# A change to a kernel

A Trainium2 kernel in Tile. Each change is traced through the code before it is run; then its result is given, and at the end why.

## The inputs

From the reference program:

~~~python
D_MODEL = 1024
BATCH = 1
SEQ = 1024
DEPTH = 1
PLE_DIM = 256
ATTN_HEADS = 8
ATTN_KV_HEADS = 2
ATTN_HEAD_DIM = 64
ATTN_GROUPS = ATTN_HEADS // ATTN_KV_HEADS
WINDOW = 128
ATTN_BLOCK = 128
ROPE_THETA = 10000.0
DN_HEADS = 4
DN_HEAD_DIM = 128
DN_CONV = 4
DN_CHUNK = 64
D_FF = 4 * D_MODEL
EPS = 1e-6
ATTN_Q = ATTN_HEADS * ATTN_HEAD_DIM
ATTN_KV = ATTN_KV_HEADS * ATTN_HEAD_DIM
DN_W = DN_HEADS * DN_HEAD_DIM
MIX_WIDTH = ATTN_Q + DN_W
SPLIT_SIZES = (ATTN_Q, ATTN_KV, ATTN_KV, DN_W, DN_W, DN_W, DN_W, DN_HEADS, DN_HEADS)
D_IN = sum(SPLIT_SIZES)
CONV_CH = 3 * DN_W
D_MIX = D_MODEL
POOL_WINDOWS = (2, 4, 8, 16)
POOL_GROUPS = len(POOL_WINDOWS)
POOL_CH = 64
POOL_WIDTH = POOL_GROUPS * POOL_CH
MAX_WIN = max(POOL_WINDOWS)
HGRN_WIDTH = D_MIX - POOL_WIDTH
HGRN_HEAD_DIM = 128
HGRN_HEADS = HGRN_WIDTH // HGRN_HEAD_DIM
CHUNK = 64
D_FF_2 = 4 * D_MODEL
RMS_EPS = 1e-5
IN_WIDTH = POOL_WIDTH + 4 * HGRN_WIDTH
_drawn_inputs = setup_inputs
def setup_inputs(seed=0):
    out = dict(first_inputs(seed))
    for name, value in second_inputs(seed + 1).items():
        if name != "x":
            out[name + "_2"] = value
    return out
def setup_inputs(seed=0):
    import zlib
    import numpy as np
    out = dict(_drawn_inputs(seed))
    spreads = {}
    factors = {'norm_mix': 3.431,
     'dn_norm': 5.731,
     'sinks': 64.0,
     'norm_mlp': 8.507,
     'norm_ple': 200.0,
     'p': 6.068,
     'w_ple_gate': 8.0,
     'w_ple_proj': 6.09}
    for name, (base, spread) in spreads.items():
        noise = np.random.default_rng([zlib.crc32(name.encode()), seed]).standard_normal(out[name].shape)
        drawn = base * np.exp(spread * noise) if base else spread * noise
        out[name] = __import__('jax').numpy.asarray(drawn.astype(out[name].dtype))
    for name, factor in factors.items():
        out[name] = (out[name] * factor).astype(out[name].dtype)
    return out
~~~

## The kernel

This version passes the check below. Parts that the changes do not touch are left out, as marked.

~~~python
import numpy as np
from contextlib import ExitStack
import concourse.bass as bass
import concourse.tile as tile
from concourse import mybir
from concourse._compat import with_exitstack
F32 = mybir.dt.float32
F32R = mybir.dt.float32r
I32 = mybir.dt.int32
ACTF = mybir.ActivationFunctionType
ALU = mybir.AluOpType
AX = mybir.AxisListType
S = 1024
D = 1024
KD = D // 128
H = 512
NC = S // 128
COLS = {}
_n = 0
for _name, _w in [
    ("norm_mix", 8), ("norm_mlp", 8), ("norm_ple", 8), ("norm_final", 8), ("norm_mix_2", 8),
    ("norm_mlp_2", 8), ("final_2", 8), ("conv", 48), ("dn_norm", 1), ("hgrn_g", 6), ("lb", 6),
    ("pool_scale", 2), ("a_log", 4), ("dt_bias", 4), ("sinks", 8), ("pool_inv", 2),
]:
    COLS[_name] = (_n, _n + _w)
    _n += _w
NSMALL = _n
CC = {}
_n = 0
for _name, _w in [
    ("ident", 128), ("ones", 128), ("triu", 128), ("slow", 128), ("perm", 128), ("masks", 7 * 128),
    ("amask", 256), ("sel", 8), ("pool_first", 32),
]:
    CC[_name] = (_n, _n + _w)
    _n += _w
NCONST = _n
TAPS = None
BK = {}
@with_exitstack
def block_kernel(ctx: ExitStack, tc: tile.TileContext, A):
    nc = tc.nc
    V, SC, G, PE = nc.vector, nc.scalar, nc.gpsimd, nc.tensor
    const = ctx.enter_context(tc.tile_pool(name="const", bufs=1))
    pt = ctx.enter_context(tc.tile_pool(name="pt", bufs=2))
    pw = ctx.enter_context(tc.tile_pool(name="pw", bufs=3))
    pu = ctx.enter_context(tc.tile_pool(name="pu", bufs=32))
    ph = ctx.enter_context(tc.tile_pool(name="ph", bufs=1))
    pd = ctx.enter_context(tc.tile_pool(name="pd", bufs=1))
    psm = ctx.enter_context(tc.tile_pool(name="psm", bufs=2, space=bass.MemoryType.PSUM))
    psx = ctx.enter_context(tc.tile_pool(name="psx", bufs=2, space=bass.MemoryType.PSUM))
    dram = ctx.enter_context(tc.tile_pool(name="dram", bufs=1, space=bass.MemoryType.DRAM))
    def tl(pool, tag, bufs, w=H, dt=F32):
        return pool.tile([128, w], dt, tag=tag, name=tag, bufs=bufs)
    def tt(tag):
        return tl(pt, tag, TBUFS[tag])
    def ty(i):
        return tl(ph, f"y{i}", NY[i])
    def tz():
        return tl(ph, "z", NZ)
    def tx():
        return tl(ph, "x", NX, H + 3)
    def td(role, lane, dt=F32):
        return tl(pd, f"{role}{lane}", 2 if role == "tmp" else 1, dt=dt)
    turn = [0, 0, 0]
    def nxt(i, n):
        turn[i] = (turn[i] + 1) % n
        return turn[i]
    def tr(dt=F32):
        i = nxt(0, 24)
        return td(ROLES[i // 3], i % 3, dt)
    def th(h, k):
        i = HTAGS[h][k]
        return tx()[:, 0:H] if i == "x" else tz() if i == "z" else ty(int(i))
    def tu():
        return pu.tile([128, H], F32R, tag="u", name="u")
    def mmps():
        return psm.tile([128, H], F32, tag="m", name="m")
    def axps(lane=None):
        lane = nxt(1, 3) if lane is None else lane
        return psx.tile([128, H], F32, tag=f"x{lane}", name=f"x{lane}")
    def sm(w, tag):
        return tl(pt, tag, 3, w)
    def tap(name, t):
        if TAPS is not None and name in TAPS:
            nc.sync.dma_start(out=TAPS[name], in_=t)
    smalls = const.tile([128, NSMALL], F32, name="smalls")
    nc.scalar.dma_start(out=smalls, in_=A["smalls"])
    consts = const.tile([128, NCONST], F32, name="consts")
    nc.scalar.dma_start(out=consts, in_=A["consts"])
    def small(name, i=0, n=1):
        a = COLS[name][0] + i
        return smalls[:, a:a + n]
    def cst(name):
        a, b = CC[name]
        return consts[:, a:b]
    ident, ones, triu, slow = cst("ident"), cst("ones"), cst("triu"), cst("slow")
    def mask(l):
        return cst("masks")[:, l * 128:(l + 1) * 128]
    def b4(ap, n=4):
        return ap.unsqueeze(1).to_broadcast([128, n, 128])
    def g4(t, n=4):
        return t.rearrange("p (a b) -> p a b", a=n)
    def col4(ap3):
        return ap3.to_broadcast([128, ap3.shape[1], 128])
    def odd(t, l, n=1):
        if n == 1:
            return t.rearrange("p (n x b) -> p n x b", x=2, b=1 << l)[:, :, 1]
        return t.rearrange("p (c n x b) -> p c n x b", c=n, x=2, b=1 << l)[:, :, :, 1]
    def odd4(ap, l):
        a = odd(ap, l)
        return a.unsqueeze(1).to_broadcast([128, 4] + list(a.shape[1:]))
    def half4(t, l):
        return t[:, 0:256].rearrange("p (c n b) -> p c n b", c=4, b=1 << l)
    def hs(h):
        return slice(h * H, (h + 1) * H)
    def cs(c):
        return slice(c * 128, (c + 1) * 128)
    def split(src, hi, lo, eng=V):
        SC.copy(hi, src)
        eng.tensor_tensor(lo, src, hi.bitcast(F32), ALU.subtract)
    def load_w(src):
        raw, hi, lo = tl(pw, "wr", 2, 1024), tl(pw, "wh", 3, 1024, F32R), tl(pw, "wl", 3, 1024, F32R)
        raw, hi, lo = [t[:, :src.shape[-1]] for t in (raw, hi, lo)]
        nc.sync.dma_start(out=raw, in_=src)
        split(raw, hi, lo)
        return hi, lo
    def acc(ps, w, off, x):
        whi, wlo = w
        for k, (xh, xl) in enumerate(x):
            s = slice(off + k * 128, off + (k + 1) * 128)
            PE.matmul(ps, whi[:, s], xh, start=(k == 0), stop=False)
            PE.matmul(ps, whi[:, s], xl, start=False, stop=False)
            PE.matmul(ps, wlo[:, s], xh, start=False, stop=(k == len(x) - 1))
    def rsqrt(v, r, a):
        V.tensor_scalar(r.bitcast(I32), v.bitcast(I32), 1, None, ALU.arith_shift_right)
        V.tensor_scalar(r.bitcast(I32), r.bitcast(I32), -1.0, float(0x5F3759DF), ALU.mult, ALU.add)
        for _ in range(3):
            V.tensor_tensor(a, r, r, ALU.mult)
            V.scalar_tensor_tensor(a, v, -0.5, a, ALU.mult, ALU.mult)
            V.scalar_tensor_tensor(r, a, 1.5, r, ALU.add, ALU.mult)
        return r
    def rms(x, eps):
        a = tt("ac")
        SC.activation(a, x[0], ACTF.Square)
        for k in range(1, KD):
            sq = tt("sq")
            SC.activation(sq, x[k], ACTF.Square)
            V.tensor_tensor(a, a, sq, ALU.add)
        ps = axps()
        for c in range(4):
            PE.matmul(ps[:, c:c + 1], a[:, cs(c)], ones[:, 0:1], start=True, stop=True)
        v, r, w = sm(4, "v4"), sm(4, "r4"), sm(4, "a4")
        V.tensor_scalar(v, ps[:, 0:4], 1.0 / D, eps, ALU.mult, ALU.add)
        rsqrt(v, r, w)
        d = tt("ac")
        V.tensor_tensor(g4(d), b4(ident), col4(r.unsqueeze(2)), ALU.mult)
        ps = axps()
        PE.matmul(ps, ones, d, start=True, stop=True)
        return ps
    def normed(x, gname, eps):
        r = rms(x, eps)
        u = []
        for k in range(KD):
            f = tt("f")
            V.scalar_tensor_tensor(f, x[k], small(gname, k), r, ALU.mult, ALU.mult)
            hi, lo = tu(), tu()
            split(f, hi, lo, G if k % 2 else V)
            u.append((hi, lo))
        return u
    def proj(u, srcs, evac, halves=(0, 1), head=0, tail=0, between=None, per=1):
        n = len(srcs)
        two = lambda a, b: [range(i, min(i + 2, b)) for i in range(a, b, 2)]
        steps = [(g, (h,)) for h in halves for g in two(0, head)]
        steps += [(g, halves) for g in two(head, n - tail)]
        steps += [(g, (h,)) for h in halves for g in two(n - tail, n)]
        for g, hv in steps:
            ws = [load_w(srcs[i]) for i in g]
            for h in hv:
                for i, w in zip(g, ws):
                    for m in range(per):
                        ps = mmps()
                        acc(ps, w, m * len(u[h]) * 128, u[h])
                        evac(i * per + m, h, ps)
                        yield
                if between is not None and h == 0 and g[-1] == n - 1:
                    between()
    def run(*tasks):
        for t in tasks:
            for _ in t:
                pass
    def weave(tasks, fill=None, rate=1.0):
        tasks, live, due = list(tasks), {}, 0.0
        while tasks or live:
            for lane in range(3):
                if lane not in live and tasks:
                    live[lane] = tasks.pop(0)(lane)
                    break
            for lane in list(live):
                if next(live[lane], "end") == "end":
                    del live[lane]
            due += rate
            while due >= 1:
                due -= 1
                if fill is not None:
                    next(fill, None)
        if fill is not None:
            run(fill)
    def mix_new(name):
        return {"d": dram.tile([D, S], F32, name=name), "u": {}, "done": set()}
    def mix_out(mix, i, h, f, direct):
        mix["done"].add((h, i))
        if direct:
            hi, lo = tu(), tu()
            split(f, hi, lo)
            mix["u"][h, i] = (hi, lo)
        else:
            nc.sync.dma_start(out=mix["d"][cs(i), hs(h)], in_=f)
    def mix_in(mix, h, rows):
        x = []
        for i in rows:
            if (h, i) not in mix["u"]:
                f = tt("f")
                nc.sync.dma_start(out=f, in_=mix["d"][cs(i), hs(h)])
                hi, lo = tu(), tu()
                split(f, hi, lo)
                mix["u"][h, i] = (hi, lo)
            x.append(mix["u"][h, i])
        return x
    def mixed(mix, h, rows):
        while not all((h, i) in mix["done"] for i in rows):
            yield
    def out_first(mix, rows, W, per, src, dst, *halves):
        n = [0]
        def ev(i, h, ps):
            n[0] += 1
            f = tt(("sq", "ac")[n[0] % 2])
            nc.sync.dma_start(out=f, in_=src[cs(i), hs(h)])
            V.tensor_tensor(f, ps, f, ALU.add)
            nc.sync.dma_start(out=dst[cs(i), hs(h)], in_=f)
        x = {}
        for h in halves:
            yield from mixed(mix, h, rows)
            x[h] = mix_in(mix, h, rows)
        yield from proj(x, W, ev, halves, per=per)
    def out_last(mix, rows, W, per, src, h):
        def ev(i, h, ps):
            x = th(h, i)
            nc.sync.dma_start(out=x, in_=src[cs(i), hs(h)])
            V.tensor_tensor(x, ps, x, ALU.add)
            hh[h][i] = x
        yield from mixed(mix, h, rows)
        yield from proj({h: mix_in(mix, h, rows)}, W, ev, (h,), per=per)
    def head_out(lane, new, o, eps, gcol, gate, mix, i, h, direct, row=None):
        sq = new()
        SC.activation(sq, o, ACTF.Square)
        v, r, a = sm(4, "hv"), sm(4, "hr"), sm(4, "ha")
        V.tensor_reduce(v, g4(sq), AX.X, ALU.add)
        if row is not None:
            V.tensor_tensor(v, v, row, ALU.mult)
            V.tensor_tensor(v, v, row, ALU.mult)
        V.tensor_scalar(v, v, 1.0 / 128, eps, ALU.mult, ALU.add)
        rsqrt(v, r, a)
        if row is not None:
            V.tensor_tensor(r, r, row, ALU.mult)
        G.tensor_tensor(g4(o), g4(o), col4(r.unsqueeze(2)), ALU.mult)
        yield
        ps = axps(lane)
        for c in range(4):
            PE.transpose(ps[:, cs(c)], o[:, cs(c)], ident)
        f = new()
        V.scalar_tensor_tensor(f, ps, gcol, gate, ALU.mult, ALU.mult)
        mix_out(mix, i, h, f, direct)
    class Normed(list):
        def __init__(self, gname, eps):
            self.f = lambda h: normed(hh[h], gname, eps)
        def __call__(self):
            self.append(self.f(len(self)))
    xs, hm = dram.tile([D, S], F32, name="xs"), dram.tile([D, S], F32, name="hm")
    hh = [[None] * KD, [None] * KD]
    mix = mix_new("mix1")
    u = []
    for h in range(2):
        x = []
        for k in range(KD):
            t = th(h, k)
            nc.sync.dma_start(out=t, in_=A["xT"][cs(k), hs(h)])
            x.append(t)
        u.append(normed(x, "norm_mix", 1e-6))
    rawba = td("tmp", 1)[:, 0:64]
    nc.scalar.dma_start(out=rawba, in_=A["w_ba"])
    wba = tl(pw, "wh", 3, 1024, F32R)
    V.memset(wba.bitcast(F32), 0.0)
    w3 = wba.rearrange("p (k c) -> p k c", k=KD)
    r3 = rawba.rearrange("p (k c) -> p k c", k=KD)
    SC.copy(w3[:, :, 0:8], r3)
    V.tensor_tensor(w3[:, :, 8:16], r3, w3[:, :, 0:8].bitcast(F32), ALU.subtract)
    baF = td("tmp", 0)
    baT = axps()
    for h in range(2):
        ps = mmps()
        for k in range(KD):
            PE.matmul(ps, wba[:, cs(k)], u[h][k][0], start=(k == 0), stop=False)
            PE.matmul(ps, wba[:, cs(k)], u[h][k][1], start=False, stop=(k == KD - 1))
        SC.copy(baF[0:16, :], ps[0:16, :])
        for c in range(4):
            o = (4 * h + c) * 8
            PE.matmul(baT[:, o:o + 8], baF[0:16, cs(c)], cst("sel")[0:16, :], start=True, stop=True)
    ba = const.tile([128, 64], F32, name="ba")
    V.tensor_copy(ba, baT[:, 0:64])
    ba3 = ba.rearrange("p (c x) -> p c x", c=NC)
    def c3(name, w=32):
        t = const.tile([128, w], F32, name=name)
        return t, t.rearrange("p (c x) -> p c x", x=4)
    beta, beta3 = c3("beta")
    tmp, tmp3 = c3("tmp")
    SC.activation(beta3, ba3[:, :, 0:4], ACTF.Sigmoid)
    xa, xa3 = c3("xa")
    V.tensor_tensor(xa3, ba3[:, :, 4:8], small("dt_bias", 0, 4).unsqueeze(1).to_broadcast([128, NC, 4]), ALU.add)
    ea = const.tile([128, 4], F32, name="ea")
    SC.activation(ea, small("a_log", 0, 4), ACTF.Exp)
    SC.activation(tmp, xa, ACTF.Abs)
    SC.activation(tmp, tmp, ACTF.Exp, scale=-1.0)
    zz, _ = c3("zz")
    V.tensor_scalar(zz, tmp, 2.0, None, ALU.add)
    V.reciprocal(zz, zz)
    V.tensor_tensor(zz, zz, tmp, ALU.mult)
    z2, _ = c3("z2")
    V.tensor_tensor(z2, zz, zz, ALU.mult)
    V.tensor_scalar(tmp, z2, 1.0 / 17, 1.0 / 15, ALU.mult, ALU.add)
    for i in (13, 11, 9, 7, 5, 3, 1):
        V.tensor_tensor(tmp, tmp, z2, ALU.mult)
        V.tensor_scalar(tmp, tmp, 1.0 / i, None, ALU.add)
    V.scalar_tensor_tensor(tmp, tmp, 2.0, zz, ALU.mult, ALU.mult)
    V.scalar_tensor_tensor(tmp, xa, 0.0, tmp, ALU.max, ALU.add)
    gg, gg3 = c3("gg")
    V.tensor_tensor(gg3, tmp3, ea.unsqueeze(1).to_broadcast([128, NC, 4]), ALU.mult)
    V.tensor_scalar(gg, gg, -1.0, None, ALU.mult)
    ps = axps()
    PE.matmul(ps[:, 0:32], triu, gg, start=True, stop=True)
    PE.matmul(ps[:, 32:64], slow, gg, start=True, stop=True)
    PE.matmul(ps[:, 64:96], ones, gg, start=True, stop=True)
    dec, dec3 = c3("dec", 96)
    SC.activation(dec, ps[:, 0:96], ACTF.Exp)
    eG3, ekd3, dl3 = dec3[:, 0:8], dec3[:, 8:16], dec3[:, 16:24]
    neg, neg3 = c3("neg")
    V.tensor_scalar(neg, dec[:, 0:32], -1.0, None, ALU.mult)
    tap("gg", gg)
    tap("beta", beta)
    def attn_in():
        cosT, sinT = [td("a", 0), td("a", 1)], [td("a", 2), td("b", 0)]
        for h in range(2):
            nc.scalar.dma_start(out=cosT[h], in_=A["cos"][:, hs(h)])
            nc.scalar.dma_start(out=sinT[h], in_=A["sin"][:, hs(h)])
        dst = [td(r, i) for r in "cdeg" for i in range(3)]
        dst = [dst[2 * i:2 * i + 2] for i in range(6)]
        def ev(i, h, ps):
            x = td("b", 1 + nxt(2, 2))
            SC.activation(x, ps, ACTF.Copy, scale=0.125 if i < 4 else 1.0)
            pp = axps()
            d = dst[i][h]
            if i < 5:
                PE.matmul(pp, cst("perm"), x, start=True, stop=True)
                t = tt("r")
                V.tensor_tensor(t, pp, sinT[h], ALU.mult)
                G.tensor_tensor(x, x, cosT[h], ALU.mult)
                G.tensor_tensor(d, x, t, ALU.add)
            else:
                for c in range(4):
                    PE.transpose(pp[:, cs(c)], x[:, cs(c)], ident)
                SC.copy(d, pp)
        return (dst[:4], dst[4], dst[5]), proj(u, [A["w_in"][16 + i] for i in range(6)], ev)
    def attn(lane, qr, kr, vT, n, kv):
        blocks = [n] if n == 0 else [n - 1, n]
        nb = len(blocks)
        w = nb * 128
        r = slice(kv * 64, kv * 64 + 64)
        am = cst("amask")[:, 256 - w:256].unsqueeze(1).to_broadcast([128, 2, w])
        po = axps(lane)
        for jj in range(2):
            ps = axps(lane)
            p3 = ps[:, :2 * w].rearrange("p (j k) -> p j k", j=2)
            for i in range(2):
                q = qr[2 * jj + i][n // 4][r, cs(n % 4)]
                if n % 4 == 0:
                    for b, m in enumerate(blocks):
                        PE.matmul(p3[:, i, cs(b)], q, kr[m // 4][r, cs(m % 4)], start=True, stop=True)
                else:
                    PE.matmul(p3[:, i], q, kr[n // 4][r, (n % 4 - 1) * 128:(n % 4 + 1) * 128], start=True, stop=True)
            e = td("ab"[jj], lane)
            e3 = e[:, :2 * w].rearrange("p (j k) -> p j k", j=2)
            V.tensor_tensor(e3, p3, am, ALU.add)
            yield
            m, nm, den, s2 = sm(2, "am"), sm(2, "an"), sm(2, "ad"), sm(2, "as")
            sk = small("sinks", kv * 4 + 2 * jj, 2)
            V.tensor_reduce(m, e3, AX.X, ALU.max)
            V.tensor_tensor(m, m, sk, ALU.max)
            V.tensor_scalar(nm, m, -1.0, None, ALU.mult)
            for i in range(2):
                SC.activation(e3[:, i], e3[:, i], ACTF.Exp, bias=nm[:, i:i + 1], accum_out=s2[:, i:i + 1])
            V.tensor_tensor(den, sk, m, ALU.subtract)
            SC.activation(den, den, ACTF.Exp)
            V.tensor_tensor(den, den, s2, ALU.add)
            V.reciprocal(den, den)
            for i in range(2):
                V.tensor_scalar(e3[:, i], e3[:, i], den[:, i:i + 1], None, ALU.mult)
            yield
            pp = axps(lane)
            for q in range(nb):
                for i in range(2):
                    PE.transpose(pp[:, cs(2 * q + i)], e3[:, i, cs(q)], ident)
            pT = td("tmp", lane)
            SC.copy(pT[:, :2 * w], pp[:, :2 * w])
            yield
            for q, m in enumerate(blocks):
                b = (m % 4) * 128 + kv * 64
                PE.matmul(po[r, jj * 256:jj * 256 + 256], vT[m // 4][:, b:b + 64],
                          pT[:, q * 256:q * 256 + 256], start=(q == 0), stop=(q == nb - 1))
        f = td("tmp", lane)
        SC.copy(f[r, :], po[r, :])
        mix["done"].update((n // 4, i) for i in range(4))
        nc.sync.dma_start(
            out=mix["d"][0:512, cs(n)].rearrange("(i q) t -> q i t", q=128)[r],
            in_=f[r, :].rearrange("p (i t) -> p i t", i=4),
        )
    tails = const.tile([128, 36], F32, name="tails")
    V.memset(tails, 0.0)
    def delta_in(j, h):
        y = []
        z = tz()
        def ev(i, h, ps):
            if i == 3:
                SC.activation(z, ps, ACTF.Sigmoid)
                V.tensor_tensor(z, ps, z, ALU.mult)
                return
            x = tx()
            tail = tails[:, (j * 3 + i) * 3:(j * 3 + i) * 3 + 3]
            SC.copy(x[:, 3:], ps)
            G.tensor_copy(x[:, 0:3], tail)
            if h == 0:
                G.tensor_copy(tail, x[:, H:])
            cw = lambda tp: small("conv", (i * 4 + j) * 4 + tp)
            t = ty(i)
            SC.activation(t, x[:, 3:], ACTF.Copy, scale=cw(3))
            for s in (1, 2, 3):
                V.scalar_tensor_tensor(t, x[:, 3 - s:3 - s + H], cw(3 - s), t, ALU.mult, ALU.add)
            r = tt("r")
            SC.activation(r, t, ACTF.Sigmoid)
            G.tensor_tensor(t, t, r, ALU.mult)
            y.append(t)
        return (y, z), proj(u, [A["w_in"][4 * j + i] for i in range(4)], ev, (h,))
    states = {}
    def delta(lane, j, h, y, z):
# ... lines 453 to 460 left out
        ps = axps(lane)
# ... lines 462 to 476 left out
        ps = axps(lane)
        PE.matmul(ps, slow, gt, start=True, stop=True)
# ... lines 479 to 482 left out
        ps = axps(lane)
        for c in range(4):
            PE.matmul(ps[:, cs(c)], kF[:, cs(c)], kF[:, cs(c)], start=True, stop=True)
        U = td("b", lane)
# ... lines 487 to 489 left out
        ps = axps(lane)
# ... lines 491 to 495 left out
        ps = axps(lane)
        for c in range(4):
            PE.transpose(ps[:, cs(c)], U[:, cs(c)], ident)
        L = td("c", lane)
        SC.copy(L, ps)
        X = td("d", lane)
# ... lines 502 to 504 left out
        for l in range(1, 7):
# ... lines 506 to 511 left out
            Y, T = td("a", lane), td("b", lane)
# ... lines 513 to 516 left out
            for c in range(4):
                PE.matmul(pz[:, c * 64:c * 64 + 64], T[:, cs(c)], Y[:, c * 64:c * 64 + 64], start=True, stop=True)
            V.tensor_tensor(odd(X, l, 4), odd(X, l, 4), half4(pz, l), ALU.subtract)
            yield
        ps = axps(lane)
        for c in range(4):
            PE.transpose(ps[:, cs(c)], kF[:, cs(c)], ident)
        nkg, kd = td("b", lane), td("a", lane)
        V.tensor_tensor(g4(nkg), g4(ps), col4(sl(neg3)), ALU.mult)
        V.tensor_tensor(g4(kd), g4(ps), col4(sl(ekd3)), ALU.mult)
        yield
        ps = axps(lane)
        for c in range(4):
            PE.transpose(ps[:, cs(c)], vF[:, cs(c)], ident)
        vr = td("tmp", lane)
        V.tensor_tensor(g4(vr), g4(ps), col4(kn.unsqueeze(2)), ALU.mult)
        ps = axps(lane)
        for c in range(4):
            PE.matmul(ps[:, cs(c)], nkg[:, cs(c)], X[:, cs(c)], start=True, stop=True)
        wT = td("c", lane)
        SC.copy(wT, ps)
        yield
        ps = axps(lane)
        for c in range(4):
            PE.matmul(ps[:, cs(c)], X[:, cs(c)], vr[:, cs(c)], start=True, stop=True)
        un = td("g", lane)
        V.tensor_tensor(g4(un), g4(ps), col4(bb.unsqueeze(2)), ALU.mult)
        st = states.get(j)
        c1 = 1 if st is None else 0
        pq = axps(lane)
        for c in range(4):
            yield
            if st is not None:
                PE.matmul(pq[:, cs(c)], qF[:, cs(c)], st, start=True, stop=True)
                pv = axps(lane)
                PE.matmul(pv[:, 0:128], wT[:, cs(c)], st, start=True, stop=True)
                V.scalar_tensor_tensor(un[:, cs(c)], pv[:, 0:128], bb[:, c:c + 1], un[:, cs(c)], ALU.mult, ALU.add)
            pk = axps(lane)
            PE.matmul(pk[:, 0:128], kd[:, cs(c)], un[:, cs(c)], start=True, stop=True)
            if st is None:
                st = tl(ph, f"S{j}", 1, 128)
                SC.copy(st, pk[:, 0:128])
            else:
                V.scalar_tensor_tensor(st, st, dl3[:, c0 + c, j:j + 1], pk[:, 0:128], ALU.mult, ALU.add)
        states[j] = st
        yield
        po = axps(lane)
        for c in range(4):
            PE.matmul(po[:, cs(c)], aT[:, cs(c)], un[:, cs(c)], start=True, stop=True)
        o = td("tmp", lane)
        if c1:
            SC.copy(o[:, 0:128], po[:, 0:128])
        r = slice(c1 * 128, H)
        V.tensor_tensor(g4(o[:, r], 4 - c1), g4(pq[:, r], 4 - c1), col4(eG3[:, c0 + c1:c0 + 4, j:j + 1]), ALU.mult)
        V.tensor_tensor(o[:, r], o[:, r], po[:, r], ALU.add)
        yield from head_out(lane, lambda: td("tmp", lane), o, 1e-6, small("dn_norm"), z, mix, 4 + j, h, h == 1 or j >= 2, qs)
    i_ = {}
    def delta_ins(*jh):
        for j, h in jh:
            x, t = delta_in(j, h)
            yield from t
            i_[j, h] = x
    def after(fill, key, make):
        def task(lane):
            while key not in i_:
                next(fill, None)
            yield from make(lane, *i_.pop(key))
        return task
    qkv, t = attn_in()
    run(t, delta_ins((0, 0)))
    weave([lambda lane, n=n, kv=kv: attn(lane, *qkv, n, kv) for n in range(NC) for kv in range(2)],
          delta_ins((1, 0), (2, 0)), RA)
    order = [(j, h) for h in range(2) for j in range(4)]
    un = Normed("norm_mlp", 1e-6)
    wa, wb = [[A["w_o"][4 * p + i] for i in range(4)] for p in range(2)]
    def fills():
        yield from delta_ins(*order[3:])
        yield from out_first(mix, range(4), wa, 2, A["xT"], hm, 0, 1)
        yield from out_last(mix, range(4, 8), wb, 2, hm, 0)
        un()
    fill = fills()
    weave([after(fill, jh, lambda lane, *x, jh=jh: delta(lane, *jh, *x)) for jh in order], fill, R1)
    run(out_last(mix, range(4, 8), wb, 2, hm, 1))
    un()
    def taph(name):
        for h in range(2):
            for k in range(KD):
                tap(f"{name}{h}{k}", hh[h][k])
    def mlp(u, up, dn, between, before=None):
        for g in range(8):
            hid = [[], []]
            def ev(i, h, ps):
                hi, lo = tr(F32R), tr(F32R)
                hid[h].append((hi, lo))
                r = tt("r")
                SC.activation(r, ps, ACTF.Relu)
                V.tensor_tensor(r, r, r, ALU.mult)
                split(r, hi, lo)
            run(proj(u, [up[4 * g + i] for i in range(4)], ev, head=UP_HEAD if g == 0 else 0))
            both = [((p,), (0, 1)) for p in range(2)]
            if g == 7 and before is not None:
                before()
            if g == 7:
                both = [((0, 1), (h,)) for h in range(2)]
            for ps_, hv in both:
                for p in ps_:
                    ws = [load_w(dn[4 * g + 2 * p + i]) for i in range(2)]
                    for h in hv:
                        for i in range(2):
# ... lines 626 to 635 left out
    def ple_in():
        def part(src):
            raw, hi, lo = ty(2), tr(F32R), tr(F32R)
            nc.sync.dma_start(out=raw, in_=src)
            split(raw, hi, lo)
            return hi, lo
        for h in range(2):
            pp_[h] += [part(A["pT"][cs(k), hs(h)]) for k in range(2)]
            wp.extend(part(A["w_proj"][2 * h + i]) for i in range(2))
    ug = Normed("norm_ple", 1e-6)
# ... lines 646 to 648 left out
    def ple_ev(i, h, ps):
        r = tt("r")
        SC.activation(r, ps, ACTF.Sigmoid)
        p2_ = axps()
        acc(p2_, wp[i // 2], (i % 2) * 256, pp_[h])
        V.tensor_tensor(r, r, p2_, ALU.mult)
        G.tensor_tensor(hh[h][i], hh[h][i], r, ALU.add)
    u = []
    def norms():
# ... lines 658 to 665 left out
        ps = axps()
# ... lines 667 to 674 left out
        R = []
# ... lines 676 to 692 left out
    gfm = const.tile([128, KD], F32, name="gfm")
# ... lines 694 to 697 left out
    lbs = const.tile([128, 6], F32, name="lbs")
    lbm = const.tile([128, 6], F32, name="lbm")
# ... lines 700 to 708 left out
    def pool_in():
        x = [[tr(), tr()], [tr(), tr()]]
        def ev(i, h, ps):
            SC.copy(x[i][h], ps)
        return x, proj(u, [A["w_in_2"][i] for i in range(2)], ev, head=2)
    def pool_mix(lane, x):
        def add(s, h, w, r=slice(0, 128)):
            o = ty(nxt(2, 3))
            (G if h else V).tensor_tensor(o[r, w:], s[h][r, w:], s[h][r, :H - w], ALU.add)
            if h:
                G.tensor_tensor(o[r, 0:w], s[1][r, 0:w], s[0][r, H - w:], ALU.add)
            else:
                G.tensor_copy(o[r, 0:w], s[0][r, 0:w])
            return o
# ... lines 723 to 744 left out
    def hgrn_in(j):
        t = [[tr() for _ in range(4)] + [tz()] for _ in range(2)]
        def ev(i, h, ps):
            q, f, k, vT, g = t[h]
            if i == 1:
                SC.activation(k, ps, ACTF.Sigmoid, scale=-1.0)
                SC.activation(f, ps, ACTF.Sigmoid)
                G.tensor_scalar(k, k, lbm[:, j:j + 1], None, ALU.mult)
                G.tensor_scalar(f, f, lbm[:, j:j + 1], lbs[:, j:j + 1], ALU.mult, ALU.add)
            elif i == 2:
                e = ty(0)
                SC.copy(e, ps)
                pp = axps()
                for c in range(4):
                    PE.transpose(pp[:, cs(c)], e[:, cs(c)], ident)
                SC.copy(vT, pp)
            else:
                d = g if i else q
                SC.activation(d, ps, ACTF.Sigmoid)
                V.tensor_tensor(d, ps, d, ALU.mult)
        return t, proj(u, [A["w_in_2"][2 + 4 * j + i] for i in range(4)], ev, head=IN2_HEAD if j == 0 else 0)
    states2 = {}
    def hgrn(lane, j, h, q, f, k, vT, g, direct):
        sc = tx()[:, 0:H]
        ps = axps(lane)
# ... lines 770 to 787 left out
        ps = axps(lane)
        for c in range(4):
            PE.transpose(ps[:, cs(c)], k[:, cs(c)], ident)
        kT = ty(lane)
        SC.copy(kT, ps)
        yield
        pk = axps(lane)
        for c in range(4):
            PE.matmul(pk[:, cs(c)], kT[:, cs(c)], vT[:, cs(c)], start=True, stop=True)
        states, st, S4 = [], states2.get(j), ty(lane)
        for c in range(4):
            states.append(st)
            new = S4[:, cs(c)]
            if st is None:
                V.tensor_copy(new, pk[:, cs(c)])
            else:
                V.scalar_tensor_tensor(new, st, f[:, c * 128 + 127:c * 128 + 128], pk[:, cs(c)], ALU.mult, ALU.add)
            st = new
# ... lines 806 to 808 left out
        for c in range(4):
            PE.matmul(po[:, cs(c)], sc[:, cs(c)], vT[:, cs(c)], start=True, stop=states[c] is None)
            if states[c] is not None:
                PE.matmul(po[:, cs(c)], q[:, cs(c)], states[c], start=False, stop=True)
        o = ty(lane)
        SC.copy(o, po)
        yield from head_out(lane, lambda: ty(lane), o, 1e-5, small("hgrn_g", j), g, mix, 2 + j, h, direct)
    i_ = {}
    def hgrn_ins(*js):
        for j in js:
            x, t = hgrn_in(j)
            yield from t
            for h in range(2):
                i_[j, h] = x[h]
    def pool_ins():
        x, t = pool_in()
        yield from t
        i_["pool"] = (x,)
    run(pool_ins(), hgrn_ins(0))
    un = Normed("norm_mlp_2", 1e-5)
    wa, wb = [A["w_out_2a"][i] for i in range(8)], [A["w_out_2b"][i] for i in range(2)]
    def fills2():
        yield from hgrn_ins(1, 2, 3, 4, 5)
        yield from out_first(mix, range(6), wa, 1, xs, hm, 0, 1)
    fill = fills2()
    tasks = [after(fill, (j, h), lambda lane, *x, j=j, h=h: hgrn(lane, j, h, *x, j >= 4)) for j in range(6) for h in range(2)]
    tasks.insert(POOL_AT, lambda lane: pool_mix(lane, *i_.pop("pool")))
    weave(tasks, fill, R5)
    run(out_last(mix, range(6, 8), wb, 4, hm, 0))
    un()
    run(out_last(mix, range(6, 8), wb, 4, hm, 1))
    un()
    taph("h5_")
    def final():
        h = final.h
        final.h += 1
        r = rms(hh[h], 1e-5)
        for k in range(KD):
            t = tt("f")
            V.scalar_tensor_tensor(t, hh[h][k], small("final_2", k), r, ALU.mult, ALU.mult)
            nc.sync.dma_start(out=A["out"][cs(k), hs(h)], in_=t)
    final.h = 0
    mlp(un, A["w_up_2"], A["w_down_2"], final)
    final()
    taph("h6_")
NX, NY, NZ = 3, (4, 3, 3), 4
HTAGS = "xxx0z121", "000zzz21"
ROLES = ("a", "b", "c", "d", "e", "g", "tmp", "tmp")
R5, R1 = 0.6, 0.35
POOL_AT = 2
RA = 0.1
WO_TAIL, UP_HEAD, GATE_HEAD, GATE_TAIL, IN2_HEAD = 4, 4, 4, 4, 4
TBUFS = {"sq": 2, "ac": 2, "r": 2, "f": 2}
def _consts():
    c = np.zeros((128, NCONST), np.float32)
    i = np.arange(128)
    def put(name, v):
        c[: v.shape[0], CC[name][0]:CC[name][0] + v.shape[1]] = v
    put("ident", np.eye(128))
    put("ones", np.ones((128, 128)))
    put("triu", i[:, None] <= i[None, :])
    put("slow", i[:, None] > i[None, :])
    put("perm", (i[:, None] ^ 32) == i[None, :])
    ms = []
    for l in range(7):
        b = 1 << l
        same = (i[:, None] // (2 * b)) == (i[None, :] // (2 * b))
        ms.append(same & ((i[:, None] // b) % 2 == 0) & ((i[None, :] // b) % 2 == 1))
    put("masks", np.concatenate(ms, 1))
    prev = np.where(i[None, :] > i[:, None], 0.0, -1e30)
    cur = np.where(i[None, :] <= i[:, None], 0.0, -1e30)
    put("amask", np.concatenate([prev, cur], 1))
    put("sel", (np.arange(16)[:, None] % 8) == np.arange(8)[None, :])
    first = np.zeros((128, 32))
    for t in range(2):
# ... lines 884 to 888 left out
def _rope():
    inv = (1.0 / (np.float32(10000.0) ** (np.arange(32, dtype=np.float32) * np.float32(2.0 / 64)))).astype(np.float32)
    ang = (np.arange(S, dtype=np.float32)[:, None] * inv[None, :]).astype(np.float32).astype(np.float64)
    cos, sin = np.cos(ang).T.astype(np.float32), np.sin(ang).T.astype(np.float32)
    return np.concatenate([cos] * 4, 0), np.concatenate([-sin, sin] * 2, 0)
def _pack(w):
    k, n = w.shape
    return w.reshape(k // 128, 128, n // 128, 128).transpose(2, 1, 0, 3).reshape(n // 128, 128, k)
def _pack_part(w, per):
    k, n = w.shape
    w = w.reshape(k // 128, 128, n // 128 // per, per, 128).transpose(2, 1, 3, 0, 4)
    return w.reshape(n // 128 // per, 128, per * k)
def _pack_down(w):
    return w.reshape(8, 4, 128, 4, 2, 128).transpose(0, 3, 2, 4, 1, 5).reshape(32, 128, 1024)
def _cols(v):
    return v.reshape(-1, 128).T
def _arrays(x, p, norm_mix, w_in, conv_w, a_log, dt_bias, dn_norm, sinks, w_o, norm_mlp, w_up, w_down,
            norm_ple, w_ple_gate, w_ple_proj, norm_final, norm_mix_g_2, w_in_2, pool_w_2, pool_scale_2,
            hgrn_lb_logits_2, hgrn_norm_g_2, w_out_2, norm_mlp_g_2, w_up_2, w_down_2, final_norm_g_2):
    a = {}
    a["xT"] = x[0].T
    a["pT"] = p[0, 0].T
    w = w_in[0]
    q, k, v = w[:, 0:512], w[:, 512:640], w[:, 640:768]
    dq, dk, dv, dz = (w[:, 768 + 512 * i:768 + 512 * (i + 1)] for i in range(4))
# ... lines 914 to 918 left out
    cols += [k, v]
    a["w_in"] = _pack(np.concatenate(cols, 1))
    a["w_ba"] = w[:, 2816:2824].reshape(8, 128, 8).transpose(1, 0, 2).reshape(128, 64)
    wo = w_o[0]
# ... lines 923 to 954 left out
def kernel(**inputs):
    import concourse.bacc as bacc
    from concourse.bass_utils import run_bass_kernel_spmd
    arrays = _arrays(**{n: np.asarray(v) for n, v in inputs.items()})
    nc = bacc.Bacc("TRN2", target_bir_lowering=False, num_devices=1)
    aps = {n: nc.dram_tensor(f"in_{n}", a.shape, F32, kind="ExternalInput").ap() for n, a in arrays.items()}
    aps["out"] = nc.dram_tensor("out_0", (D, S), F32, kind="ExternalOutput").ap()
    with tile.TileContext(nc) as tc:
        block_kernel(tc, aps)
    r = run_bass_kernel_spmd(nc, [{f"in_{n}": a for n, a in arrays.items()}], core_ids=[0])
    return np.ascontiguousarray(r.results[0]["out_0"].T).reshape(1, S, D)
~~~

## The check

Each version is built for the chip and then run in the instruction-level simulator with its race detector on. The run must end, and the outputs must be finite and agree with the reference within bounds. A version can fail by a data race, a semaphore race, a deadlock, NaN or inf, wrong values, a read of memory that it has not written, or a refusal by the build. The simulator fills memory that was never written with NaN and refuses most reads of bytes that still belong to an earlier tile. Tile gives a tile its slot at its first write; tiles of one tag take their slots in the order in which the code first writes them, while other ready work may be reordered; a deadlock over slots is found when the kernel is built. The race detector takes semaphore waits and drains, with what follows from them, as order. Queue order serves between TensorE's matmuls and transposes, except in the row-tile case below; on another engine it does not order a compute instruction's write after an earlier compute instruction's read, whatever the distance. It also counts as data races, when nothing orders them, two engines on one PSUM bank and 32-partition quadrant, reads included; two matmuls from different row tiles of one tiling mode into one bank and quadrant; and two Pool instructions in which different Q7 cores both read or both write the same 16 partitions, the cores being counted from each operand's start partition. A wait on an engine's compute instruction covers its earlier compute instructions. Most reads of SBUF or PSUM bytes last written under another tensor's name are refused, padding included.

## Change 1, to the kernel above

~~~diff
--- before.py
+++ after.py
@@ -28,12 +28,12 @@
 CC = {}
 _n = 0
 for _name, _w in [
-    ("ident", 128), ("ones", 128), ("triu", 128), ("slow", 128), ("perm", 128), ("masks", 7 * 128),
+    ("ident", 128), ("ones", 128), ("perm", 128), ("triu", 128), ("slow", 128), ("masks", 7 * 128),
     ("amask", 256), ("sel", 8), ("pool_first", 32),
 ]:
     CC[_name] = (_n, _n + _w)
     _n += _w
-NCONST = _n
+NCONST, NFIRST = _n, 384
 TAPS = None
 BK = {}
 @with_exitstack
@@ -85,14 +85,13 @@
             nc.sync.dma_start(out=TAPS[name], in_=t)
     smalls = const.tile([128, NSMALL], F32, name="smalls")
     nc.scalar.dma_start(out=smalls, in_=A["smalls"])
-    consts = const.tile([128, NCONST], F32, name="consts")
-    nc.scalar.dma_start(out=consts, in_=A["consts"])
+    consts = [const.tile([128, n], F32, name=f"consts{i}") for i, n in enumerate((NFIRST, NCONST - NFIRST))]
     def small(name, i=0, n=1):
         a = COLS[name][0] + i
         return smalls[:, a:a + n]
     def cst(name):
         a, b = CC[name]
-        return consts[:, a:b]
+        return consts[0][:, a:b] if b <= NFIRST else consts[1][:, a - NFIRST:b - NFIRST]
     ident, ones, triu, slow = cst("ident"), cst("ones"), cst("triu"), cst("slow")
     def mask(l):
         return cst("masks")[:, l * 128:(l + 1) * 128]
@@ -118,10 +117,13 @@
     def split(src, hi, lo, eng=V):
         SC.copy(hi, src)
         eng.tensor_tensor(lo, src, hi.bitcast(F32), ALU.subtract)
-    def load_w(src):
-        raw, hi, lo = tl(pw, "wr", 2, 1024), tl(pw, "wh", 3, 1024, F32R), tl(pw, "wl", 3, 1024, F32R)
-        raw, hi, lo = [t[:, :src.shape[-1]] for t in (raw, hi, lo)]
-        nc.sync.dma_start(out=raw, in_=src)
+    early = []
+    def load_w(src, queue=nc.sync):
+        if early and queue is nc.sync:
+            return early.pop(0)
+        raw = tl(pw, "wr", 2, 1024)[:, :src.shape[-1]]
+        queue.dma_start(out=raw, in_=src)
+        hi, lo = [tl(pw, t, 3, 1024, F32R)[:, :src.shape[-1]] for t in ("wh", "wl")]
         split(raw, hi, lo)
         return hi, lo
     def acc(ps, w, off, x):
@@ -139,17 +141,20 @@
             V.scalar_tensor_tensor(a, v, -0.5, a, ALU.mult, ALU.mult)
             V.scalar_tensor_tensor(r, a, 1.5, r, ALU.add, ALU.mult)
         return r
-    def rms(x, eps):
+    def rms(x, eps, r=None):
         a = tt("ac")
         SC.activation(a, x[0], ACTF.Square)
         for k in range(1, KD):
             sq = tt("sq")
-            SC.activation(sq, x[k], ACTF.Square)
+            if r is not None and k % 2:
+                G.tensor_tensor(sq, x[k], x[k], ALU.mult)
+            else:
+                SC.activation(sq, x[k], ACTF.Square)
             V.tensor_tensor(a, a, sq, ALU.add)
         ps = axps()
         for c in range(4):
             PE.matmul(ps[:, c:c + 1], a[:, cs(c)], ones[:, 0:1], start=True, stop=True)
-        v, r, w = sm(4, "v4"), sm(4, "r4"), sm(4, "a4")
+        v, r, w = sm(4, "v4"), sm(4, "r4") if r is None else r, sm(4, "a4")
         V.tensor_scalar(v, ps[:, 0:4], 1.0 / D, eps, ALU.mult, ALU.add)
         rsqrt(v, r, w)
         d = tt("ac")
@@ -157,8 +162,8 @@
         ps = axps()
         PE.matmul(ps, ones, d, start=True, stop=True)
         return ps
-    def normed(x, gname, eps):
-        r = rms(x, eps)
+    def normed(x, gname, eps, r=None):
+        r = rms(x, eps) if r is None else r
         u = []
         for k in range(KD):
             f = tt("f")
@@ -278,36 +283,85 @@
     xs, hm = dram.tile([D, S], F32, name="xs"), dram.tile([D, S], F32, name="hm")
     hh = [[None] * KD, [None] * KD]
     mix = mix_new("mix1")
-    u = []
-    for h in range(2):
-        x = []
+    xx, xg, u, Rs = [[], []], [[], []], [None, None], [None, None]
+    r8 = const.tile([128, NC], F32, name="r8")
+    def start(h):
         for k in range(KD):
             t = th(h, k)
             nc.sync.dma_start(out=t, in_=A["xT"][cs(k), hs(h)])
-            x.append(t)
-        u.append(normed(x, "norm_mix", 1e-6))
-    rawba = td("tmp", 1)[:, 0:64]
+            xx[h].append(t)
+        for k in range(KD):
+            hi, lo, g = tu(), tu(), small("norm_mix", k)
+            SC.activation(hi, xx[h][k], ACTF.Copy, scale=g)
+            V.scalar_tensor_tensor(lo, xx[h][k], g, hi.bitcast(F32), ALU.mult, ALU.subtract)
+            xg[h].append((hi, lo))
+        Rs[h] = td("b", 1 + h)
+        SC.copy(Rs[h], rms(xx[h], 1e-6, r8[:, 4 * h:4 * h + 4]))
+    early += [load_w(A["w_in"][16 + i], nc.scalar) for i in range(2)]
+    nc.scalar.dma_start(out=consts[0], in_=A["consts"][:, 0:NFIRST])
+    start(0)
+    nc.scalar.dma_start(out=consts[1], in_=A["consts"][:, NFIRST:])
+    ba = const.tile([128, 64], F32, name="ba")
+    ba3 = ba.rearrange("p (c x) -> p c x", c=NC)
+    wba = const.tile([128, 128], F32R, name="wba")
+    w3 = wba.rearrange("p (k c) -> p k c", k=KD)
+    rawba = td("b", 1)[:, 0:64]
     nc.scalar.dma_start(out=rawba, in_=A["w_ba"])
-    wba = tl(pw, "wh", 3, 1024, F32R)
-    V.memset(wba.bitcast(F32), 0.0)
-    w3 = wba.rearrange("p (k c) -> p k c", k=KD)
     r3 = rawba.rearrange("p (k c) -> p k c", k=KD)
     SC.copy(w3[:, :, 0:8], r3)
     V.tensor_tensor(w3[:, :, 8:16], r3, w3[:, :, 0:8].bitcast(F32), ALU.subtract)
-    baF = td("tmp", 0)
-    baT = axps()
-    for h in range(2):
+    def gates_in(h):
         ps = mmps()
         for k in range(KD):
-            PE.matmul(ps, wba[:, cs(k)], u[h][k][0], start=(k == 0), stop=False)
-            PE.matmul(ps, wba[:, cs(k)], u[h][k][1], start=False, stop=(k == KD - 1))
+            for i in range(2):
+                PE.matmul(ps[0:16, :], w3[:, k], xg[h][k][i], start=(k == 0 and i == 0), stop=(k == KD - 1 and i == 1))
+        baF = td("tmp", h)
         SC.copy(baF[0:16, :], ps[0:16, :])
-        for c in range(4):
-            o = (4 * h + c) * 8
-            PE.matmul(baT[:, o:o + 8], baF[0:16, cs(c)], cst("sel")[0:16, :], start=True, stop=True)
-    ba = const.tile([128, 64], F32, name="ba")
-    V.tensor_copy(ba, baT[:, 0:64])
-    ba3 = ba.rearrange("p (c x) -> p c x", c=NC)
+        baT = axps()
+        for c in range(4):
+            PE.matmul(baT[:, c * 8:c * 8 + 8], baF[0:16, cs(c)], cst("sel")[0:16, :], start=True, stop=True)
+        V.tensor_tensor(
+            ba3[:, 4 * h:4 * h + 4], baT[:, 0:32].rearrange("p (c x) -> p c x", c=4),
+            r8[:, 4 * h:4 * h + 4].unsqueeze(2).to_broadcast([128, 4, 8]), ALU.mult,
+        )
+    def attn_in():
+        cosT, sinT = [td("a", 0), td("a", 1)], [td("a", 2), td("b", 0)]
+        dst = [td(r, i) for r in "cdeg" for i in range(3)]
+        dst = [dst[2 * i:2 * i + 2] for i in range(6)]
+        def rope_in(h):
+            for t, n in ((cosT, "cos"), (sinT, "sin")):
+                nc.scalar.dma_start(out=t[h], in_=A[n][:, hs(h)])
+                G.tensor_tensor(t[h], t[h], Rs[h], ALU.mult)
+        def ev(i, h, ps):
+            x = td("tmp", nxt(2, 3))
+            SC.activation(x, ps, ACTF.Copy, scale=0.125 if i < 4 else 1.0)
+            pp = axps()
+            d = dst[i][h]
+            if i < 5:
+                PE.matmul(pp, cst("perm"), x, start=True, stop=True)
+                t = tt("r")
+                V.tensor_tensor(t, pp, sinT[h], ALU.mult)
+                G.tensor_tensor(x, x, cosT[h], ALU.mult)
+                G.tensor_tensor(d, x, t, ALU.add)
+            else:
+                for c in range(4):
+                    PE.transpose(pp[:, cs(c)], x[:, cs(c)], ident)
+                V.tensor_tensor(g4(d), g4(pp), col4(r8[:, 4 * h:4 * h + 4].unsqueeze(2)), ALU.mult)
+        rope_in(0)
+        t = proj(xg, [A["w_in"][16 + i] for i in range(6)], ev, head=6)
+        for i in range(XB):
+            next(t)
+        start(1)
+        rope_in(1)
+        for i in range(6 - XB):
+            next(t)
+        gates_in(0)
+        u[0] = normed(xx[0], "norm_mix", None, Rs[0])
+        run(t)
+        gates_in(1)
+        u[1] = normed(xx[1], "norm_mix", None, Rs[1])
+        return dst[:4], dst[4], dst[5]
+    qkv = attn_in()
     def c3(name, w=32):
         t = const.tile([128, w], F32, name=name)
         return t, t.rearrange("p (c x) -> p c x", x=4)
@@ -346,29 +400,6 @@
     V.tensor_scalar(neg, dec[:, 0:32], -1.0, None, ALU.mult)
     tap("gg", gg)
     tap("beta", beta)
-    def attn_in():
-        cosT, sinT = [td("a", 0), td("a", 1)], [td("a", 2), td("b", 0)]
-        for h in range(2):
-            nc.scalar.dma_start(out=cosT[h], in_=A["cos"][:, hs(h)])
-            nc.scalar.dma_start(out=sinT[h], in_=A["sin"][:, hs(h)])
-        dst = [td(r, i) for r in "cdeg" for i in range(3)]
-        dst = [dst[2 * i:2 * i + 2] for i in range(6)]
-        def ev(i, h, ps):
-            x = td("b", 1 + nxt(2, 2))
-            SC.activation(x, ps, ACTF.Copy, scale=0.125 if i < 4 else 1.0)
-            pp = axps()
-            d = dst[i][h]
-            if i < 5:
-                PE.matmul(pp, cst("perm"), x, start=True, stop=True)
-                t = tt("r")
-                V.tensor_tensor(t, pp, sinT[h], ALU.mult)
-                G.tensor_tensor(x, x, cosT[h], ALU.mult)
-                G.tensor_tensor(d, x, t, ALU.add)
-            else:
-                for c in range(4):
-                    PE.transpose(pp[:, cs(c)], x[:, cs(c)], ident)
-                SC.copy(d, pp)
-        return (dst[:4], dst[4], dst[5]), proj(u, [A["w_in"][16 + i] for i in range(6)], ev)
     def attn(lane, qr, kr, vT, n, kv):
         blocks = [n] if n == 0 else [n - 1, n]
         nb = len(blocks)
@@ -582,8 +613,7 @@
                 next(fill, None)
             yield from make(lane, *i_.pop(key))
         return task
-    qkv, t = attn_in()
-    run(t, delta_ins((0, 0)))
+    run(delta_ins((0, 0)))
     weave([lambda lane, n=n, kv=kv: attn(lane, *qkv, n, kv) for n in range(NC) for kv in range(2)],
           delta_ins((1, 0), (2, 0)), RA)
     order = [(j, h) for h in range(2) for j in range(4)]
@@ -853,6 +883,7 @@
     taph("h6_")
 NX, NY, NZ = 3, (4, 3, 3), 4
 HTAGS = "xxx0z121", "000zzz21"
+XB = 3
 ROLES = ("a", "b", "c", "d", "e", "g", "tmp", "tmp")
 R5, R1 = 0.6, 0.35
 POOL_AT = 2
~~~

### Trace

1. The hunks, in order.
- `CC`: `perm` moves to columns 256:384, `triu` to 384:512 and `slow` to 512:640. `NFIRST = 384`.
- `consts` becomes two const tiles of 384 and `NCONST - 384` columns, and `cst` picks between them.
- `load_w` gains `queue` and the `early` list. Tags `wr` (2), `wh` and `wl` (3).
- `rms` and `normed` gain `r`. In `rms`, odd squares go to Pool, and the statistic lands in a slice of `r8`.
- The prologue: `start(h)` writes `xx`, `xg` (tag `u`, 32 slots) and `Rs[h]` (tag `b1` or `b2`). `rawba` moves from `tmp1` to `td("b", 1)`. `wba` becomes a const tile of 128 columns. `gates_in(h)` and `attn_in` are rewritten. `ba` is now written per half.
- The old `attn_in` and its call are removed, and `XB = 3` is added.

2. Constants. Does any slice straddle the two tiles? `ident` is 0:128, `ones` 128:256 and `perm` 256:384, each with `b <= 384`. `triu` starts exactly at 384, so it becomes 0:128 of the second tile. `_consts` fills by `CC[name][0]`, so the host layout follows. The DMAs cover `[:, 0:NFIRST]` and `[:, NFIRST:]`, and the widths match. Both tiles carry their own `name`, as do the many const tiles made through `c3`'s single variable `t`, so they do not share one slot. The first read of `ones` (in `rms`) follows the first DMA in code, and `sel` and `triu` are read after the second.

3. `early`. Does the list hand the right weights over? The two early loads pass `nc.scalar`, so they never pop. `proj(..., head=6)` gives steps (0,1), (2,3), (4,5) for h=0 and then the same for h=1. The first step calls `load_w` on sources 16 and 17 and pops exactly those, after which the list is empty. `wh` holds 2 of 3 slots. The third load takes slot 3, and the fourth waits for weight 0, whose readers (24 matmuls for i=0, h=0) do not depend on later weights. No cycle comes from here.

4. `rms` with `r`. The tuple `v, r, w = sm(4, "v4"), sm(4, "r4") if r is None else r, sm(4, "a4")` parses as three values. `G.tensor_tensor(sq, x[k], x[k], ALU.mult)` reads SBUF only, which is legal for Pool, which per the Trainium skill's PSUM page cannot touch PSUM. The int32 bitcast of an fp32 slice stays at 4-byte alignment.

5. `x` tiles. `start(0)` and `start(1)` hold 16 through `th`: x 3, z 1+3, y0 1+3, y1 2+1, y2 1+1. The limits `NX=3`, `NZ=4` and `NY=(4,3,3)` suffice.

6. Tag `u`. Each `start(h)` writes `hi, lo` for 8 values of k, so 16 tiles. After `start(1)`, which comes before `gates_in(0)` in code, 32 of 32 slots have been given. `u[0] = normed(xx[0], "norm_mix", None, Rs[0])` then asks for tile 33. Which slot can free? The tiles of `xg[0]` are read by the h=0 projections and last by `gates_in(0)`: `PE.matmul(ps[0:16, :], w3[:, k], xg[h][k][i], ...)`. The tiles of `xg[1]` are read later still, by `run(t)` and `gates_in(1)`. So every slot for `u[0]` has to come from `xg[0]` after `gates_in(0)`'s matmuls. On its own that is an order, not a cycle, provided those matmuls can run.

7. Tag `b1`. `td` gives `2 if role == "tmp" else 1` slots, so `b1` has one. In `start(0)`, `Rs[h] = td("b", 1 + h)` with h=0 is `b1`, and its first write is the `SC.copy` at the end of `start(0)`. Then `rawba = td("b", 1)[:, 0:64]` is a second tile of `b1`, first written by `nc.scalar.dma_start(out=rawba, in_=A["w_ba"])`. Can the second get the slot? Only when the first is released, and a release depends on all accessors of the tile, later ones in the code included. The readers of `Rs[0]` are `rope_in(0)`'s `G.tensor_tensor(t[h], t[h], Rs[h], ALU.mult)` and the eight `V.scalar_tensor_tensor(f, x[k], small(gname, k), r, ...)` in `normed(xx[0], ..., Rs[0])`.

8. Can those eight reads finish without `rawba`? Each writes `f = tt("f")`, with `TBUFS["f"] = 2`.
- k=0 and k=1 can fill both `f` slots.
- k=2 needs the first `f` released, hence `split(f, hi, lo, ...)` done for k=0.
- That split writes `hi` and `lo` into tag `u` tiles 33 and 34, which by step 6 need `xg[0]` tiles released.
- Those are released after `gates_in(0)`'s matmuls, which read `w3`.
- `w3` is written by `SC.copy(w3[:, :, 0:8], r3)` and the subtract, which read `rawba`.
- `rawba` waits for `Rs[0]`, whose k=2..7 readers are the blocked ones.

The chain closes on itself.

9. Does reordering break the ring? The edges are data (`rawba` to `w3` to matmul, `f` to split) and slots (`b1` 1, `f` 2, `u` 32). Tag `u` could only supply another slot from `xg[1]`, but every `xg[1]` tile is last read in `gates_in(1)`, which also reads `w3`. Tag order bars `rawba` from taking `b1` before `Rs[0]`, because the `SC.copy` into `Rs[0]` comes first in code. Whichever engine moves first, no edge goes away. In the old code `rawba` was in `tmp1` and no `Rs` tile existed, so `b1` held nothing across the gates.

10. The other places, briefly. `gates_in` writes `ps[0:16, :]` with M=16 and reads just those rows, so dropping the memset of `wba` leaves no unwritten column read: each `w3[:, k]` is 16 columns, both eights written. `ba3` rows 4h:4h+4 are both written before `Sigmoid`. Distributing the scale `r` over q, k and v through `cosT`, `sinT` and the transposed `r8` columns is consistent, since the rotation is linear per token.

11. Weighing. Steps 2 to 5 and 10 show no earlier fault. The ring of steps 6 to 9 exists on every schedule and is one over tile slots, so it should be met when the kernel is built, before any value is computed. The forecast is a deadlock between `rawba` and `Rs[0]` on the single `b1` slot, tied through `gates_in(0)` and the full `u` tag.

Verdict before the run: it deadlocks (chance of passing: 3 in 100).

### Result

The version deadlocked.

~~~text
DeadlockException: Deadlock detected!
Tile b1_201 (needed by I-202, InstDMACopy from kernel.py::309) is waiting for a slot of tag 'b1' (without tag= or offset=, a tile's tag is its name) of pool 'pd' (bufs=1); all of that tag's slots are held by b1_150.
Tile u_574 (needed by I-576, InstTensorCopy from kernel.py::118) is waiting for a slot of tag 'u' (without tag= or offset=, a tile's tag is its name) of pool 'pu' (bufs=32); all of that tag's slots are held by u_118, u_119, u_122, u_123, u_126, u_127, u_130, u_131, u_134, u_135, u_138, u_139, u_142, u_143, u_146, u_147, u_352, u_353, u_356, u_357, u_360, u_361, u_364, u_365, u_368, u_369, u_372, u_373, u_376, u_377, u_380, u_381.
Tile f_584 (needed by I-585, InstTensorScalarPtr from kernel.py::170) is waiting for a slot of tag 'f' (without tag= or offset=, a tile's tag is its name) of pool 'pt' (bufs=2); all of that tag's slots are held by f_572, f_578.
Tile sq_5442 (needed by I-5443, InstDMACopy from kernel.py::242) is waiting for a slot of tag 'sq' (without tag= or offset=, a tile's tag is its name) of pool 'pt' (bufs=2); all of that tag's slots are held by sq_5156, sq_5308.
Tile ac_5385 (needed by I-5386, InstDMACopy from kernel.py::242) is waiting for a slot of tag 'ac' (without tag= or offset=, a tile's tag is its name) of pool 'pt' (bufs=2); all of that tag's slots are held by ac_4945, ac_5231.
Tile wh_706 (needed by I-708, InstTensorCopy from kernel.py::118) is waiting for a slot of tag 'wh' (without tag= or offset=, a tile's tag is its name) of pool 'pw' (bufs=3); all of that tag's slots are held by wh_622, wh_628, wh_700.
Tile wr_782 (needed by I-783, InstDMACopy from kernel.py::125) is waiting for a slot of tag 'wr' (without tag= or offset=, a tile's tag is its name) of pool 'pw' (bufs=2); all of that tag's slots are held by wr_704, wr_776.
If the tiles on a line above must be live at the same time, raise bufs= for their tag or give some of them another tag.
[cut]
~~~

## Trying a fix

Steps 6 to 9 found it: `b1_201` is `rawba` and `b1_150` is `Rs[0]`; `u_574` is the first blocked split of `u[0]`, and `f_584` waits behind `f_572` and `f_578`. `rawba` needs a tag free of `Rs`, so it returns to `tmp1`.

~~~diff
--- before.py
+++ after.py
@@ -306,5 +306,5 @@
     wba = const.tile([128, 128], F32R, name="wba")
     w3 = wba.rearrange("p (k c) -> p k c", k=KD)
-    rawba = td("b", 1)[:, 0:64]
+    rawba = td("tmp", 1)[:, 0:64]
     nc.scalar.dma_start(out=rawba, in_=A["w_ba"])
     r3 = rawba.rearrange("p (k c) -> p k c", k=KD)
~~~

`tmp1` has two slots, and `rawba` is its first tile, released once both halves of `w3` are written. `gates_in(0)` can then run and free the 16 `u` tiles of `xg[0]`; `gates_in(1)` frees those of `xg[1]`. The later `tmp1` tiles in `ev` and `gates_in(1)` hold nothing that `rawba` needs. No space is added. The rest is a fault in later code that the build never reached, or a race or value error. Chance of passing: 87 in 100.

The patched version passed the check.

The pass confirms the ring through `b1`, `u` and `f`, and shows that no other fault the check can see lay behind it; the patched version was not run on a chip. The patch cures the fault by taking away the slot edge. It gives up only the move of `rawba` to `b1`, and `rawba` holds one of two `tmp1` slots until `w3` is written. A const tile of 64 columns is another candidate, untested.

## Why change 1 failed

The rule is the code's own slot count, `2 if role == "tmp" else 1`, together with Tile's release of a slot only after the tile's last reader. A tile whose last readers need the product of the next tile in its one-slot tag can never be released. Before the change `rawba` was in `td("tmp", 1)`, there was no `Rs`, and the gate matmuls read `u` itself.

On a chip. The build stops while the instructions are being ordered, so no program exists and nothing reaches a chip.

The trace in hindsight. Steps 6 to 9 decided it, and they hold: the full `u` tag, the single `b1` slot and the two `f` slots. Recounted: 16 `u` tiles per `start`, 32 held; `f` blocked at its third tile; 24 matmuls per weight and half. The `x`, `z` and `y` totals of step 5 also agree (x 3, z 4, y0 4, y1 3, y2 2). The deadlock at build fits step 9, that reordering does not open the ring. The patched version's pass fits steps 2 to 5 and 10, which found no other fault in the constants, the early weights or the gate scaling.

To carry over. When a change parks a long-lived tile in a one-slot tag, check whether a later tile of that tag feeds work that must finish before the first tile's last readers can run, whether they wait for its data or for slots that it frees, here in `u` and `f`. A tag of more slots closes the same ring when all of its slots are held in this way.
